# A change to a kernel

A Trainium2 kernel in Tile for eight cores. Each change is traced through the code before it is run; then its result is given, and at the end why.

## The inputs

From the reference program:

~~~python
D_MODEL = 1024
BATCH = 1
SEQ = 2048
DEPTH = 1
D_MIX = D_MODEL
A_HEADS = 4
A_HEAD_DIM = 128
A_WIDTH = A_HEADS * A_HEAD_DIM
SGU_CHUNK = 128
B_HEADS = 4
B_HEAD_V = 128
B_HEAD_K = 64
B_WIDTH_V = B_HEADS * B_HEAD_V
B_WIDTH_K = B_HEADS * B_HEAD_K
GATE_RANK = 16
GATE_TAU = 16.0
GLA_CHUNK = 64
OFF_U = 0
OFF_V = OFF_U + A_WIDTH
OFF_Q = OFF_V + A_WIDTH
OFF_K = OFF_Q + B_WIDTH_K
OFF_BV = OFF_K + B_WIDTH_K
OFF_G = OFF_BV + B_WIDTH_V
OFF_LR = OFF_G + B_WIDTH_V
D_IN = OFF_LR + GATE_RANK
D_FF = 2816
CONV_K = 3
EPS = 1e-6
kernel_name = "hybrid_sgu_gla_convffn_block"
_first_inputs = setup_float32
_narrow_inputs = setup_float32
~~~

The reference program's inputs, by name, type and shape, before any split over the cores:

~~~text
x: bfloat16 [1, 2048, 1024]
norm_mix_pre: bfloat16 [1, 1024]
w_in: bfloat16 [1, 1024, 2576]
sgu_ln_g: bfloat16 [1, 512]
sgu_ln_b: bfloat16 [1, 512]
sgu_w_s: bfloat16 [1, 4, 128, 128]
sgu_b: bfloat16 [1, 4, 128]
gla_w_gk: bfloat16 [1, 16, 256]
gla_b_gk: bfloat16 [1, 256]
gla_norm_g: bfloat16 [1, 128]
w_out: bfloat16 [1, 1024, 1024]
norm_mix_post: bfloat16 [1, 1024]
norm_ffn_pre: bfloat16 [1, 1024]
w_up: bfloat16 [1, 1024, 5632]
conv_w: bfloat16 [1, 3, 5632]
conv_b: bfloat16 [1, 5632]
w_down: bfloat16 [1, 2816, 1024]
norm_ffn_post: bfloat16 [1, 1024]
~~~

## The kernel

This version passes the check below. Parts that the changes do not touch are left out, as marked.

~~~python
import numpy as np
import concourse.bass as bass
import concourse.tile as tile
from concourse import mybir
from concourse.libnrt import (
    TRN2_NUM_CORES_PER_NODE,
    PhysicalAddress,
    get_dma_mask_from_physical,
    logical_to_physical_core_id,
)
BF = mybir.dt.bfloat16
F32 = mybir.dt.float32
I32 = mybir.dt.int32
ALU = mybir.AluOpType
AF = mybir.ActivationFunctionType
AX = mybir.AxisListType
ET = mybir.EngineType
NT = 2
P = 128
D = 1024
KO = 8
DFF = 2816
FT = 22
EPS = 1e-6
NW = 11
BIG = 1e18
NF = 3
def input_shard_spec():
    return {"x": (None, ("core_a", "core_b", "hbm"), None)}
def kernel(tc, ins, outs):
    nc = tc.nc
    PE, V, S, G, SY = nc.tensor, nc.vector, nc.scalar, nc.gpsimd, nc.sync
    groups = [list(range(8))]
    ins = {k: v[tuple([slice(None)] * len(v.shape))] for k, v in ins.items()}
    x_in = ins["x"][0]
    w_in = ins["w_in"][0].rearrange("(ko p) c -> p ko c", p=P)
# ... lines 37 to 48 left out
    with ExitStack() as es:
        cpool = es.enter_context(tc.sbuf_pool(name="const", bufs=1))
        wpool = es.enter_context(tc.sbuf_pool(name="w", bufs=NW))
        kpool = es.enter_context(tc.sbuf_pool(name="keep", bufs=1))
        pspool = es.enter_context(tc.psum_pool(name="ps", bufs=8))
        def ps(dt=F32, shape=(P, 512), nm="ps"):
            return pspool.tile(list(shape), dt, tag="ps", name=nm)
        es.enter_context(tc.manual_schedule(engines=None))
        x = kpool.tile([P, NT, D], BF, name="x")
        r0 = cpool.tile([16, P], BF, name="r0")
        wgk = cpool.tile([17, 256], BF, name="wgk")
        lrw = cpool.tile([P, KO, 16], BF, name="lrw")
        SY.dma_start(out=x[:, 0, :], in_=x_in[0:P, :])
        S.dma_start(out=r0[0:8, :], in_=ins["norm_mix_pre"][0].rearrange("(a b) -> a b", b=P))
        SY.dma_start(out=x[:, 1, :], in_=x_in[P:2 * P, :])
        S.dma_start(out=r0[8:16, :], in_=ins["norm_ffn_pre"][0].rearrange("(a b) -> a b", b=P))
        SY.dma_start(out=lrw[:], in_=w_in[:, :, 2560:2576])
# ... lines 66 to 74 left out
        wt = {}
        def load(i, after=None):
            kind, a = chunks[i]
            tl = wpool.tile([P, 4096], BF, tag="w", name=f"w{i}")
            dm = []
            if kind == "in":
                v = tl[:].rearrange("p (k c) -> p k c", k=8)
                n = 256 if i == 0 else 512
                for c in ((256, 0) if i == 0 else (0,)):
                    dm.append(SY.dma_start(out=v[:, :, c:c + n], in_=w_in[:, :, a + c:a + c + n]))
            elif kind == "out":
                v = tl[:].rearrange("p (k c) -> p k c", k=4)
                dm.append(SY.dma_start(out=v, in_=w_out[:, a:a + 4, :]))
            elif kind == "up":
                v = tl[:].rearrange("p (k h c) -> p k h c", k=8, h=2)
                for h in range(2):
                    dm.append(SY.dma_start(out=v[:, :, h, :],
                                           in_=w_up[:, :, h * DFF + a * 256:h * DFF + (a + 1) * 256]))
            else:
                n = min(4, FT - 4 * a)
                v = tl[:].rearrange("p (k c) -> p k c", k=4)
                dm.append(SY.dma_start(out=v[:, 0:n, :], in_=w_dn[:, 4 * a:4 * a + n, :]))
            wt[i] = v
            if after is not None:
                tc.add_manual_dep(dm[0].ins, after.ins.name,
                                  mybir.DependencyInfo(mybir.DependencyClass.Sync, mybir.DependencyReason.DATA),
                                  reason="the exchange goes ahead of this load")
        load(0)
        SY.dma_start(out=wgk[0:16, :], in_=ins["gla_w_gk"][0])
        SY.dma_start(out=wgk[16:17, :], in_=ins["gla_b_gk"])
        load(1)
        ws = cpool.tile([P, 4, P], BF, name="ws")
        SY.dma_start(out=ws[:], in_=ins["sgu_w_s"][0].rearrange("h t s -> t h s"))
        lng = cpool.tile([P, 512], BF, name="lng")
        SY.dma_start(out=lng[:], in_=ins["sgu_ln_g"].partition_broadcast(P))
        lnb = cpool.tile([P, 512], BF, name="lnb")
        SY.dma_start(out=lnb[:], in_=ins["sgu_ln_b"].partition_broadcast(P))
        load(2)
        pid = SY.partition_id()
        prev_s = cpool.tile([P, 24], F32, name="prev_s")
        SY.dma_start(out=prev_s[:], in_=prev_d[bass.ds(pid, 1), :, :].rearrange("o p f -> (o p) f"))
        load(3)
        bs = cpool.tile([1, 512], BF, name="bs")
        SY.dma_start(out=bs[:], in_=ins["sgu_b"].rearrange("o h t -> o (h t)"))
        gng = cpool.tile([1, P], BF, name="gng")
        SY.dma_start(out=gng[:], in_=ins["gla_norm_g"])
        cw = ins["conv_w"][0].rearrange("i (f c) -> i f c", c=P)
        r1 = cpool.tile([88, P], BF, name="r1")
        SY.dma_start(out=r1[:], in_=ins["conv_w"][0, 0:2, :].rearrange("i (f c) -> (i f) c", c=P))
        r2 = cpool.tile([88, P], BF, name="r2")
        SY.dma_start(out=r2[0:44, :], in_=cw[2])
        SY.dma_start(out=r2[44:88, :], in_=ins["conv_b"][0].rearrange("(f c) -> f c", c=P))
        load(4)
        epsc = cpool.tile([P, 1], F32, name="epsc")
        V.memset(epsc[:], EPS)
        ones_f = cpool.tile([P, P], BF, name="ones_f")
        V.memset(ones_f[:], 1.0)
        onesr = cpool.tile([P, P], F32, name="onesr")
        V.memset(onesr[:], 1.0)
        sp0 = cpool.tile([P, 1], F32, name="sp0")
        S.activation(sp0[:], epsc[:], AF.Softplus)
        ident = cpool.tile([P, P], BF, name="ident")
        G.affine_select(out=ident[:], in_=ones_f[:], pattern=[[-1, P]], compare_op=ALU.is_equal,
                        fill=0.0, base=0, channel_multiplier=1)
        nhalf = cpool.tile([P, 4], F32, name="nhalf")
        G.memset(nhalf[:], -0.5)
        lrT = cpool.tile([17, NT * P], BF, name="lrT")
        G.memset(lrT[:], 1.0)
        tri = cpool.tile([P, P], BF, name="tri")
        G.affine_select(out=tri[:], in_=ones_f[:], pattern=[[1, P]], compare_op=ALU.is_ge,
                        fill=0.0, base=0, channel_multiplier=-1)
        ea = es.enter_context(ExitStack())
        apool = ea.enter_context(tc.sbuf_pool(name="act", bufs=1))
        spool = ea.enter_context(tc.sbuf_pool(name="small", bufs=2))
        attnT = [apool.tile([P, 4, P], BF, name=f"attnT{t}") for t in range(NT)]
        uab = apool.tile([P, 2, 256], BF, name="uab")
        sinb = apool.tile([P, 2, 256], BF, name="sinb")
        rec = kpool.tile([P, 8, 130], I32, name="rec")
        recb = rec[:].bitcast(BF)
        hal = kpool.tile([P, 8, KO], I32, name="hal")
# ... lines 155 to 157 left out
        def keep_warm(n, dst):
            for _ in range(n):
                PE.matmul(dst[:, 0:P], ones_f[:], ones_f[:], start=True, stop=True)
        gcol = cpool.tile([P, 16], F32, name="gcol")
        gpre = gcol[:, 0:8]
        gffn = gcol[:, 8:16]
        hT = apool.tile([P, KO, NT * P], BF, name="hT")
        msx = kpool.tile([P, NT], F32, name="msx")
        xtp = {}
        def x_transpose(t):
            for g, (lo, hi) in enumerate(((0, 5), (5, 8))):
                tp = ps(BF, (P, 1024), f"xT{t}{g}")
                xtp[t, g] = tp[:].rearrange("p (k c) -> p k c", k=8)
                for k in range(lo, hi):
                    PE.transpose(xtp[t, g][:, k, :], x[:, t, k * P:(k + 1) * P], ident[:])
        def x_sq(t):
            junk = spool.tile([P, D], BF, tag="junk", name=f"junk{t}", bufs=1)
            S.activation(junk[:], x[:, t, :], AF.Square, scale=1.0 / 32, accum_out=msx[:, t:t + 1])
# ... lines 176 to 191 left out
        msxe = kpool.tile([P, NT], F32, name="msxe")
        V.tensor_scalar(msxe[:], msx[:], EPS, None, ALU.add)
        msx4 = kpool.tile([P, NT], F32, name="msx4")
        V.tensor_scalar(msx4[:], msxe[:], 4.0, None, ALU.mult)
        rs = kpool.tile([P, NT], F32, name="rs")
        G.tensor_tensor(rs[:], msxe[:], nhalf[:, 0:NT], ALU.pow)
        dg = spool.tile([P, NT, P], F32, name="dg", bufs=1)
        for t in range(NT):
            V.tensor_scalar(dg[:, t, :], ident[:], rs[:, t:t + 1], None, ALU.mult)
        rsh = kpool.tile([P, NT], F32, name="rsh")
# ... lines 202 to 213 left out
        def qk(dst, m, off):
            for k in range(KO):
                PE.matmul(dst[:, m * 256:(m + 1) * 256], wqk[:, k, off + m * P:off + (m + 1) * P], hT[:, k, :],
                          start=k == 0, stop=k == KO - 1)
# ... lines 218 to 221 left out
        rsb = apool.tile([P, 256], F32, name="rsb")
# ... lines 223 to 229 left out
        gk = apool.tile([P, NT, 256], BF, name="gk")
        S.activation(gk[:].rearrange("p t f -> p (t f)"), pg[:], AF.Softplus, scale=-1.0)
        S.activation(sp0[:], gk[:, 0, 0:1], AF.Exp, scale=-1.0)
        kT = apool.tile([P, 4, P], BF, name="kT")
# ... lines 234 to 242 left out
        bT = apool.tile([P, 4, P], F32, name="bT")
        V.tensor_copy(bT[:].rearrange("p a i -> p (a i)"), pb[:])
        nb = apool.tile([P, 6], F32, name="nb")
# ... lines 246 to 248 left out
        ed = apool.tile([P, 6, P], BF, name="ed")
# ... lines 250 to 252 left out
        pd = apool.tile([P, 4], F32, name="pd")
        pay = apool.tile([P, 130], I32, name="pay")
# ... lines 255 to 258 left out
        qT = apool.tile([P, 4, P], BF, name="qT")
        V.scalar_tensor_tensor(qT[:].rearrange("p (m t) i -> p m (t i)", m=2),
                               pq[:].rearrange("p (m n) -> p m n", m=2), 0.125, rsb2, ALU.mult, ALU.mult)
        kdT = apool.tile([P, 6, P], BF, name="kdT")
# ... lines 263 to 266 left out
        for b in range(4):
            n = 32 * (b + 1)
            dk = spool.tile([P, 4, n], F32, tag=f"dk{b}", name=f"dk{b}", bufs=1)
            G.tensor_tensor(dk[:], bT[:, :, 0:n], cen[:, :, b, 15:16].to_broadcast([P, 4, n]), ALU.subtract)
            dks.append(dk)
        vb = apool.tile([P, NT, 512], BF, name="vb")
        pkd = ps(BF, (P, 1024), "pkd")
        kd = apool.tile([P, 6, P], BF, name="kd")
        def vb_mm(t):
            pv = ps(nm=f"pv{t}")
            for k in range(KO):
                PE.matmul(pv[:], hT[:, k, t * P:(t + 1) * P], wt[1][:, k, :], start=k == 0, stop=k == KO - 1)
            S.activation(vb[:, t, :], pv[:], AF.Copy, scale=rs[:, t:t + 1])
# ... lines 280 to 284 left out
        dq = apool.tile([P, 4, P], F32, name="dq")
# ... lines 286 to 288 left out
        eb = apool.tile([P, 4, P], BF, name="eb")
# ... lines 290 to 294 left out
        va = apool.tile([P, NT, 512], BF, name="va")
        pva = [None, None]
        def va_mm(t, lo, hi):
            if lo == 0:
                pva[t] = ps(nm=f"pva{t}")
            for k in range(lo, hi):
                PE.matmul(pva[t][:], hT[:, k, t * P:(t + 1) * P], wt[2][:, k, :], start=k == 0, stop=k == KO - 1)
        qi = apool.tile([P, 4, P], BF, name="qi")
        V.tensor_tensor(qi[:], qT[:], eb[:], ALU.mult)
        qg = apool.tile([P, 2, P], BF, name="qg")
        for m in range(2):
            G.tensor_scalar(qg[:, m, :], qi[:, 2 * m + 1, :], pd[:, 2 * m:2 * m + 1], None, ALU.mult)
        qc = apool.tile([P, 4, P], BF, name="qc")
        V.scalar_tensor_tensor(qc[:], dq[:], BIG, qT[:], ALU.min, ALU.mult)
        kc = [apool.tile([P, 4, 32 * (b + 1)], BF, name=f"kc{b}") for b in range(4)]
        def kc_op(b):
            V.scalar_tensor_tensor(kc[b][:], dks[b][:], BIG, kT[:, :, 0:32 * (b + 1)], ALU.min, ALU.mult)
# ... lines 312 to 322 left out
        def head_of(t_, s):
            return t_[s * 64:(s + 1) * 64, :].rearrange("p (m s v) -> p m s v", m=2, s=2)[:, :, s, :]
# ... lines 325 to 329 left out
        load(5, after=sent1)
        load(6)
        load(7)
        gpost = cpool.tile([P, D], BF, name="gpost")
        SY.dma_start(out=gpost[:], in_=ins["norm_mix_post"].partition_broadcast(P))
        gfpost = cpool.tile([P, D], BF, name="gfpost")
        SY.dma_start(out=gfpost[:], in_=ins["norm_ffn_post"].partition_broadcast(P))
        for i in range(8, NW):
            load(i)
        S.activation(dks[3][:], dks[3][:], AF.Exp, scale=1.0 / 16)
        for s in range(2):
            S.activation(uab[s * 64:(s + 1) * 64, :, s * P:(s + 1) * P], head_of(pU, s), AF.Copy)
        S.activation(sp0[:], dks[3][:, 0, 0:1], AF.Gelu)
        for b in range(4):
            kc_op(b)
        cwT = cpool.tile([P, 2, 88], F32, name="cwT")
        pc = ps(BF, (P, 1024), "pc")
        for i, r in enumerate((r1, r2)):
            PE.transpose(pc[:, i * 88:(i + 1) * 88], r[:], ident[0:88, 0:88])
        PE.transpose(pc[:, 176:177], gng[:], ident[0:1, 0:1])
        V.tensor_copy(cwT[:].rearrange("p a f -> p (a f)"), pc[:, 0:176])
        gngc = cpool.tile([P, 1], F32, name="gngc")
        V.tensor_copy(gngc[:], pc[:, 176:177])
        pws = ps(BF, (P, 1024), "pws")
        wsT = cpool.tile([P, 4, P], BF, name="wsT")
        for h in range(4):
            PE.transpose(pws[:, h * P:(h + 1) * P], ws[:, h, :], ident[:])
        V.tensor_tensor(wsT[:], pws[:, 0:512].rearrange("p (h t) -> p h t", h=4),
                        tri[:].unsqueeze(1).to_broadcast([P, 4, P]), ALU.mult)
        vgs, vst = {}, {}
        def va_gelu(t):
            vgs[t] = spool.tile([P, 512], F32, tag="vg", name=f"vg{t}", bufs=3)
            vs = vst[t] = spool.tile([P, 4], F32, tag="vs", name=f"vs{t}")
            S.activation(vgs[t][:], pva[t][:], AF.Gelu, scale=rs[:, t:t + 1], accum_out=vs[:, 0:1])
            V.tensor_scalar(vs[:, 1:2], vs[:, 0:1], -1.0 / 512, None, ALU.mult)
            vj = spool.tile([P, 512], BF, tag="vj", name=f"vj{t}", bufs=1)
            S.activation(vj[:], vgs[t][:], AF.Square, bias=vs[:, 1:2], accum_out=vs[:, 2:3])
        def va_norm(t):
            vs = vst[t]
            V.tensor_scalar(vs[:, 2:3], vs[:, 2:3], 1.0 / 512, EPS, ALU.mult, ALU.add)
            G.tensor_tensor(vs[:, 3:4], vs[:, 2:3], nhalf[:, 0:1], ALU.pow)
        vos = {}
        def va_out(t):
            vs = vst[t]
            vn = spool.tile([P, 512], BF, tag="vn", name=f"vn{t}", bufs=2)
            V.tensor_scalar(vn[:], vgs[t][:], vs[:, 1:2], vs[:, 3:4], ALU.add, ALU.mult)
            vo = vos[t] = spool.tile([P, 512], BF, tag="vo", name=f"vo{t}", bufs=2)
            V.tensor_tensor(vo[:], vn[:], lng[:], ALU.mult)
        def va_add(t):
            V.tensor_tensor(va[:, t, :], vos[t][:], lnb[:], ALU.add)
        uT = apool.tile([P, NT, 4, P], BF, name="uT")
        pus, us = {}, {}
        def u_mm(t):
            pus[t] = ps(nm=f"puT{t}")
            for m in range(4):
                for k in range(KO):
                    PE.matmul(pus[t][:, m * P:(m + 1) * P], wt[3][:, k, m * P:(m + 1) * P],
                              hT[:, k, t * P:(t + 1) * P], start=k == 0, stop=k == KO - 1)
        def u_gelu(t):
            us[t] = spool.tile([P, 4, P], F32, tag="vg", name=f"us{t}", bufs=3)
            V.tensor_tensor(us[t][:], pus[t][:].rearrange("p (m i) -> p m i", m=4),
                            rsb[:, t * P:(t + 1) * P].unsqueeze(1).to_broadcast([P, 4, P]), ALU.mult)
            S.activation(uT[:, t, :, :], us[t][:], AF.Gelu)
        pavs = {}
        def attn_mm(t):
            pavs[t] = [ps(nm=f"pa{t}{s}")[:, 0:256].rearrange("p (m i) -> p m i", m=2) for s in range(2)]
            for b in range(4):
                n = 32 * (b + 1)
                for m in range(2):
                    for s in range(2):
                        pr = slice(s * 64, (s + 1) * 64)
                        PE.matmul(pavs[t][s][0:n, m, 32 * b:32 * b + 32], kc[b][pr, 2 * m + t, :],
                                  qc[pr, 2 * m + t, 32 * b:32 * b + 32], start=True, stop=True)
        def attn_mask(t, pieces=range(8)):
            av = attnT[t][:].rearrange("p (m s) i -> p m s i", s=2)
            for b, s in ((i // 2, i % 2) for i in pieces):
                    n = 32 * (b + 1)
                    V.tensor_tensor(av[0:n, :, s, 32 * b:32 * b + 32], pavs[t][s][0:n, :, 32 * b:32 * b + 32],
                                    tri[0:n, 32 * b:32 * b + 32].unsqueeze(1).to_broadcast([n, 2, 32]), ALU.mult)
        sg = apool.tile([P, NT, 512], BF, name="sg")
        pgos, ths = {}, {}
        def g_mm(t, lo, hi):
            if lo == 0:
                pgos[t] = ps(nm=f"pgo{t}")
            for k in range(lo, hi):
                PE.matmul(pgos[t][:], hT[:, k, t * P:(t + 1) * P], wt[4][:, k, :], start=k == 0, stop=k == KO - 1)
        def g_tanh(t):
            ths[t] = spool.tile([P, 512], F32, tag="vg", name=f"th{t}", bufs=3)
            S.activation(ths[t][:], pgos[t][:], AF.Tanh, scale=rsh[:, t:t + 1])
        def g_gate(t):
            V.scalar_tensor_tensor(sg[:, t, :], ths[t][:], 1.0, pgos[t][:], ALU.add, ALU.mult)
        oT = apool.tile([P, KO, NT * P], BF, name="oT")
        pzs, pos, orr, obs = {}, {}, {}, {}
        def z_mm(t):
            pz = pzs[t] = ps(nm=f"pz{t}")
            PE.matmul(pz[:], ones_f[0:1, :], bs[0:1, :], start=True, stop=False)
            for h in range(4):
                PE.matmul(pz[:, h * P:(h + 1) * P], va[:, t, h * P:(h + 1) * P], wsT[:, h, :], start=False, stop=h == 3)
        def z_out(t):
            V.tensor_tensor(oT[:, 0:4, t * P:(t + 1) * P], pzs[t][:].rearrange("p (h i) -> p h i", h=4),
                            uT[:, t, :, :], ALU.mult)
        def po_mm(t):
            po = pos[t] = ps(nm=f"po{t}")
            for h in range(4):
                PE.matmul(po[:, h * P:(h + 1) * P], attnT[t][:, h, :], vb[:, t, h * P:(h + 1) * P],
                          start=h == 0, stop=False)
            for m in range(2):
                dst = po[:, m * 256:(m + 1) * 256]
                if t == 1:
                    PE.matmul(dst, qi[:, 2 * m + 1, :], uab[:, m, :], start=False, stop=False)
                    PE.matmul(dst, qg[:, m, :], sinb[:, m, :], start=False, stop=m == 1)
                else:
                    PE.matmul(dst, qi[:, 2 * m, :], sinb[:, m, :], start=False, stop=m == 1)
        def po_norm(t):
            oss = spool.tile([P, 4], F32, tag="oss", name=f"oss{t}")
            for h in range(4):
                osq = spool.tile([P, P], BF, tag="osq", name=f"osq{t}{h}")
                S.activation(osq[:], pos[t][:, h * P:(h + 1) * P], AF.Square, scale=128 ** -0.5, accum_out=oss[:, h:h + 1])
            oa = spool.tile([P, 4], F32, tag="oa", name=f"oa{t}")
            orr[t] = spool.tile([P, 4], F32, tag="orr", name=f"orr{t}")
            V.tensor_scalar(oa[:], oss[:], EPS, msx4[:, t:t + 1], ALU.add, ALU.mult)
            G.tensor_tensor(orr[t][:], oa[:], nhalf[:], ALU.pow)
        def gla_ob(t):
            o1 = spool.tile([P, 512], BF, tag="o1", name=f"o1{t}")
            for h in range(4):
                S.activation(o1[:, h * P:(h + 1) * P], pos[t][:, h * P:(h + 1) * P], AF.Copy, scale=orr[t][:, h:h + 1])
            ob = obs[t] = spool.tile([P, 512], BF, tag="ob", name=f"ob{t}", bufs=2)
            V.tensor_tensor(ob[:], o1[:], sg[:, t, :], ALU.mult)
        pots = {}
        def pot_alloc(t):
            pots[t] = ps(BF, (P, 1024), f"pot{t}")
        def gla_tail(t):
            for h in range(4):
                PE.transpose(pots[t][:, h * P:(h + 1) * P], obs[t][:, h * P:(h + 1) * P], ident[:])
            for q in range(2):
                S.activation(oT[:, 4 + 2 * q:6 + 2 * q, t * P:(t + 1) * P],
                             pots[t][:, q * 256:(q + 1) * 256].rearrange("p (h i) -> p h i", h=2), AF.Copy, scale=gngc[:])
        x1 = kpool.tile([P, NT, D], F32, name="x1")
        m2 = kpool.tile([P, NT, D], BF, name="m2")
        h2T = kpool.tile([P, KO, 2 + NT * P], BF, name="h2T")
        pm = {0: [None, None], 1: [None, None]}
        def out_mm(t, half, n):
            if half == 0:
                pm[t][n] = ps(nm=f"pm{t}{n}")
            for k in range(4):
                PE.matmul(pm[t][n][:], oT[:, 4 * half + k, t * P:(t + 1) * P], wt[5 + half][:, k, n * 512:(n + 1) * 512],
                          start=half == 0 and k == 0, stop=half == 1 and k == 3)
        mn = [kpool.tile([P, 16], F32, name=f"mn{t}") for t in range(NT)]
        dgs = [[kpool.tile([P, P], BF, name=f"dg{t}{i}") for i in range(2)] for t in range(NT)]
        def mix_sq(t, n):
            jj = spool.tile([P, 512], BF, tag="jj", name=f"j{t}{n}", bufs=1)
            S.activation(jj[:], pm[t][n][:], AF.Square, scale=1.0 / 32, accum_out=mn[t][:, n:n + 1])
        def mix_r(t):
            a = mn[t]
            V.scalar_tensor_tensor(a[:, 2:3], a[:, 0:1], EPS, a[:, 1:2], ALU.add, ALU.add)
            G.tensor_tensor(a[:, 3:4], a[:, 2:3], nhalf[:, 0:1], ALU.pow)
        def mix_m2(t, n):
            c = slice(n * 512, (n + 1) * 512)
            V.tensor_tensor(m2[:, t, c], pm[t][n][:], gpost[:, c], ALU.mult)
            jj = spool.tile([P, 512], BF, tag="jd", name=f"jd{t}{n}", bufs=1)
            S.activation(jj[:], m2[:, t, c], AF.Square, scale=1.0 / 32, accum_out=mn[t][:, 5 + 2 * n:6 + 2 * n])
        def mix_c(t, n):
            c = slice(n * 512, (n + 1) * 512)
            jj = spool.tile([P, 512], BF, tag="jc", name=f"jc{t}{n}", bufs=1)
            V.scalar_tensor_tensor(jj[:], m2[:, t, c], 2.0 / D, x[:, t, c], ALU.mult, ALU.mult,
                                   accum_out=mn[t][:, 4 + 2 * n:5 + 2 * n])
        def mix_diag(t):
            a = mn[t]
            r = a[:, 3:4]
            V.tensor_tensor(a[:, 8:10], a[:, 4:6], a[:, 6:8], ALU.add)
            V.tensor_scalar(a[:, 10:11], a[:, 9:10], r, a[:, 8:9], ALU.mult, ALU.add)
            V.tensor_scalar(a[:, 11:12], a[:, 10:11], r, msxe[:, t:t + 1], ALU.mult, ALU.add)
            V.tensor_scalar(a[:, 13:14], a[:, 11:12], EPS, None, ALU.max)
            G.tensor_tensor(a[:, 12:13], a[:, 13:14], nhalf[:, 0:1], ALU.pow)
            V.tensor_scalar(dgs[t][0][:], ident[:], a[:, 12:13], None, ALU.mult)
            V.tensor_scalar(dgs[t][1][:], ident[:], a[:, 12:13], r, ALU.mult, ALU.mult)
        h2ps = {}
        def h2_mm(t):
            for g in range(2):
                tp = h2ps[t, g] = ps(nm=f"h2T{t}{g}")
                for k in range(4 * g, 4 * g + 4):
                    d = tp[:, (k % 4) * P:(k % 4 + 1) * P]
                    PE.matmul(d, x[:, t, k * P:(k + 1) * P], dgs[t][0][:], start=True, stop=False)
                    PE.matmul(d, m2[:, t, k * P:(k + 1) * P], dgs[t][1][:], start=False, stop=True)
        def h2_out(t):
            for k in range(4):
                S.activation(h2T[:, k, 2 + t * P:2 + (t + 1) * P], h2ps[t, 0][:, k * P:(k + 1) * P], AF.Copy,
                             scale=gcol[:, 8 + k:9 + k])
            V.tensor_tensor(h2T[:, 4:8, 2 + t * P:2 + (t + 1) * P], h2ps[t, 1][:].rearrange("p (k c) -> p k c", k=4),
                            gffn[:, 4:8].unsqueeze(2).to_broadcast([P, 4, P]), ALU.mult)
        va_gelu(1)
        va_mm(0, 0, 8)
# ... lines 522 to 525 left out
        decm = spool.tile([P, 2, 8], F32, name="decm")
        pvb = prev_s[:, 0:8].unsqueeze(1).to_broadcast([P, 2, 8])
        recd = rec[:].bitcast(F32)[:, :, 128:130]
        V.tensor_tensor(decm[:], recd.rearrange("p r m -> p m r"), pvb, ALU.mult)
        attn_mask(0, (0,))
        V.tensor_tensor(decm[:], decm[:], prev_s[:, 8:16].unsqueeze(1).to_broadcast([P, 2, 8]), ALU.add)
        suf = spool.tile([P, 2, 8], F32, name="suf")
        V.memset(suf[:, :, 7:8], 1.0)
        for m in range(2):
            V.tensor_tensor_scan(suf[:, m, 0:7][:, ::-1], decm[:, m, 1:8][:, ::-1], onesr[:, 0:7], 1.0, ALU.mult, ALU.mult)
        va_norm(1)
        swm = spool.tile([P, 2, 8], F32, name="swm")
        V.tensor_tensor(swm[:], suf[:], pvb, ALU.mult)
        sp_ = apool.tile([P, 7, P], F32, name="sp_")
        G.tensor_tensor(sp_[:], recb[:, 0:7, P:2 * P], swm[:, 1, 0:7].unsqueeze(2).to_broadcast([P, 7, P]), ALU.mult)
        G.tensor_tensor(sp_[:, 0:3, :], sp_[:, 0:3, :], sp_[:, 3:6, :], ALU.add)
        G.tensor_tensor(sp_[:, 0, :], sp_[:, 0, :], sp_[:, 6, :], ALU.add)
        G.tensor_tensor(sp_[:, 0, :], sp_[:, 0, :], sp_[:, 1, :], ALU.add)
        for s in range(2):
            pr = slice(s * 64, (s + 1) * 64)
            G.tensor_tensor(sinb[pr, 1, s * P:(s + 1) * P], sp_[pr, 0, :], sp_[pr, 2, :], ALU.add)
        sin = apool.tile([P, P], F32, name="sin")
        attn_mask(0, (1,))
        V.tensor_scalar(sin[:], recb[:, 0, 0:P], swm[:, 0, 0:1], None, ALU.mult)
        attn_mask(0, (2,))
        for r in range(1, 6):
            V.scalar_tensor_tensor(sin[:], recb[:, r, 0:P], swm[:, 0, r:r + 1], sin[:], ALU.mult, ALU.add)
            attn_mask(0, (r + 2,))
        for s in range(2):
            pr = slice(s * 64, (s + 1) * 64)
            V.scalar_tensor_tensor(sinb[pr, 0, s * P:(s + 1) * P], recb[pr, 6, 0:P], swm[pr, 0, 6:7], sin[pr, :],
                                   ALU.mult, ALU.add)
        u_mm(1)
        u_gelu(1)
        g_mm(1, 0, 8)
        g_tanh(1)
        po_mm(1)
        po_norm(1)
        va_out(1)
        va_add(1)
        va_norm(0)
        g_gate(1)
        u_mm(0)
        z_mm(1)
        z_out(1)
        u_gelu(0)
        gla_ob(1)
        va_out(0)
        va_add(0)
        po_mm(0)
        po_norm(0)
        g_mm(0, 0, 8)
        g_tanh(0)
        g_gate(0)
        out_mm(1, 0, 0)
        pot_alloc(1)
        gla_tail(1)
        out_mm(1, 0, 1)
        z_mm(0)
        z_out(0)
        gla_ob(0)
        out_mm(1, 1, 0)
        mix_sq(1, 0)
        mix_m2(1, 0)
        mix_c(1, 0)
        out_mm(1, 1, 1)
        mix_sq(1, 1)
        mix_r(1)
        mix_m2(1, 1)
        mix_c(1, 1)
        out_mm(0, 0, 0)
        pot_alloc(0)
        gla_tail(0)
        out_mm(0, 0, 1)
        mix_diag(1)
        out_mm(0, 1, 0)
        mix_sq(0, 0)
        mix_m2(0, 0)
        h2_mm(1)
        h2_out(1)
        out_mm(0, 1, 1)
        hp = kpool.tile([P, KO], I32, name="hp")
        V.tensor_copy(hp[:].bitcast(BF).rearrange("p (k c) -> p k c", k=KO), h2T[:, :, 2 * P:2 * P + 2])
        cc.remote_dma_broadcast_einops(hal[:], hp[:], remote_sem=hsem, repeat="R p f -> S p R f")
        sent2 = cc.last_trigger
        cc.wait_inc(hsem, 16, acquire=[hal[:]])
        ccx.close()
        load(NW, after=sent2)
        for i in range(NW + 1, NW + 7):
            load(i)
        mix_sq(0, 1)
        mix_r(0)
        mix_m2(0, 1)
        mix_c(0, 0)
        mix_c(0, 1)
        mix_diag(0)
        NN = NT * P
        pps = {}
        def up(f, lo, hi, first, last):
            c, o = 7 + f // 2, (f % 2) * P
            for h in range(2):
                if (f, h) not in pps:
                    pps[f, h] = ps(nm=f"up{f}_{h}")
                for k in range(KO):
                    PE.matmul(pps[f, h][:, lo:hi], wt[c][:, k, h, o:o + P], h2T[:, k, lo:hi],
                              start=first and k == 0, stop=last and k == KO - 1)
        for f in range(NF):
            up(f, 2 + P, 2 + NN, True, False)
        h2_mm(0)
        h2_out(0)
        S.activation(sp0[:], msxe[:, 0:1], AF.Gelu_apprx_tanh)
        halb = hal[:].bitcast(BF)
        ht = kpool.tile([P, 16, 8], F32, name="ht")
        V.tensor_tensor(ht[:], halb.rearrange("p r c -> p c r"), prev_s[:, 16:24].unsqueeze(1).to_broadcast([P, 16, 8]),
                        ALU.mult)
        hr = kpool.tile([P, 16], F32, name="hr")
        V.tensor_reduce(hr[:], ht[:], AX.X, ALU.add)
        V.tensor_copy(h2T[:, :, 0:2], hr[:].rearrange("p (k c) -> p k c", c=2))
        for t in (1, 0):
            G.tensor_scalar(x1[:, t, :], m2[:, t, :], mn[t][:, 3:4], None, ALU.mult)
            G.tensor_tensor(x1[:, t, :], x1[:, t, :], x[:, t, :], ALU.add)
        ea.close()
        apool = es.enter_context(tc.sbuf_pool(name="ffn", bufs=1, reuse_waits="tile"))
        spool = es.enter_context(tc.sbuf_pool(name="small2", bufs=3, reuse_waits="tile"))
        aT = apool.tile([P, FT, NN], BF, name="aT")
        fin = [apool.tile([P, 7, D], BF, name=f"fin{t}") for t in range(NT)]
        ge_in = {}
        def gate(f):
            res = ge_in.pop(f)
            ge = spool.tile([P, NN], BF, tag="ge", name=f"ge{f}", bufs=3)
            S.activation(ge[:], res[0][:], AF.Gelu_apprx_tanh)
            V.tensor_tensor(aT[:, f, :], ge[:], res[1][:], ALU.mult)
        for f in range(FT):
            res = []
            up(f, 0, 2 + (P if f < NF else NN), f >= NF, True)
            for h in range(2):
                col = h * FT + f
                pp = pps[f, h]
                y0 = spool.tile([P, NN], F32, tag="y0", name=f"y0_{f}_{h}", bufs=4)
                S.activation(y0[:], pp[:, 2:NN + 2], AF.Identity, bias=cwT[:, 1, 44 + col:45 + col],
                             scale=cwT[:, 1, col:col + 1])
                y1 = spool.tile([P, NN], F32, tag="y1", name=f"y1_{f}_{h}", bufs=4)
                V.scalar_tensor_tensor(y1[:], pp[:, 1:NN + 1], cwT[:, 0, 44 + col:45 + col], y0[:], ALU.mult, ALU.add)
                y2 = spool.tile([P, NN], BF, tag="y2", name=f"y2_{f}_{h}", bufs=6)
                V.scalar_tensor_tensor(y2[:], pp[:, 0:NN], cwT[:, 0, col:col + 1], y1[:], ALU.mult, ALU.add)
                res.append(y2)
            ge_in[f] = res
# ... lines 673 to 676 left out
        gate(FT - 1)
        cc = ccx.enter_context(tc.collective(replica_groups=groups, shared_outs=[f_[:] for f_ in fin], sems=8))
        outv = out.rearrange("(r t p) d -> t p r d", t=NT, p=P)
        arrivals = [[(0, list(range(1, 8)))], [(r, [r]) for r in (1, 3, 5, 4, 7, 2, 6)]]
        def gather_rank0(t, src):
            for arm in tc.SwitchCoreId([ET.Pool, ET.SP], n=2 * TRN2_NUM_CORES_PER_NODE):
                node = arm.node_id_4 & 1
                rank = arm.logical % 8
                base = arm.logical - rank
                def phys(r):
                    return logical_to_physical_core_id(base + r, node, trn_type="TRN2")
                dst = phys(0)
                if rank == 0:
                    SY.dma_start(out=outv[t][:, 0, :], in_=src[:])
                    cc.wait_entry_barrier(synchronizes=[fin[t][:]])
                    for sem, rs_ in arrivals[t]:
                        n = sum(bin(get_dma_mask_from_physical(phys(r), dst)).count("1") for r in rs_)
                        part = fin[t][:, rs_[0] - 1:rs_[-1], :]
                        cc.wait_inc(cc.sems[sem], n, acquire=[part])
                        SY.dma_start(out=outv[t][:, rs_[0]:rs_[-1] + 1, :], in_=part)
                else:
                    pa = PhysicalAddress.from_phys(dst)
                    cc.remote_dma(fin[t][:, rank - 1, :], src[:], remote_sem=cc.sems[[s for s, rs_ in arrivals[t] if rank in rs_][0]], pid=pa.pnc, routing_id=pa.rid,
                                  dma_engine_mask=get_dma_mask_from_physical(phys(rank), dst))
        def ffn_norm(t, pmt, ot):
            a = spool.tile([P, 4], F32, tag="na", name=f"fa{t}")
            m2 = spool.tile([P, D], F32, tag="m2", name=f"fm2{t}", bufs=2)
            for n in range(2):
                jj = spool.tile([P, 512], BF, tag="jj", name=f"fj{t}{n}", bufs=1)
                S.activation(jj[:], pmt[n][:], AF.Square, scale=1.0 / 32, accum_out=a[:, n:n + 1])
                if n == 1:
                    V.scalar_tensor_tensor(a[:, 2:3], a[:, 0:1], EPS, a[:, 1:2], ALU.add, ALU.add)
                    G.tensor_tensor(a[:, 3:4], a[:, 2:3], nhalf[:, 0:1], ALU.pow)
                V.tensor_tensor(m2[:, n * 512:(n + 1) * 512], pmt[n][:], gfpost[:, n * 512:(n + 1) * 512], ALU.mult)
            rr = a[:, 3:4]
            for c, e in ((slice(0, 512), V), (slice(512, 1024), V)):
                e.scalar_tensor_tensor(ot[:, c], m2[:, c], rr, x1[:, t, c], ALU.mult, ALU.add)
        for t in range(NT):
            pd_ = [ps(nm=f"pdn{t}{n}") for n in range(2)]
            for n in range(2):
                for f in range(FT):
                    PE.matmul(pd_[n][:], aT[:, f, t * P:(t + 1) * P], wt[18 + f // 4][:, f % 4, n * 512:(n + 1) * 512],
                              start=f == 0, stop=f == FT - 1)
            ot = apool.tile([P, D], BF, name=f"ot{t}")
            ffn_norm(t, pd_, ot)
            gather_rank0(t, ot)
        ccx.close()
~~~

## The check

Each version is built for the chip and then run in the instruction-level simulator with its race detector on. The run must end, and the outputs must be finite and agree with the reference within bounds. A version can fail by a data race, a semaphore race, a deadlock, NaN or inf, wrong values, a read of memory that it has not written, or a refusal by the build. The simulator fills memory that was never written with NaN and refuses most reads of bytes that still belong to an earlier tile. Tile gives a tile its slot at its first write; tiles of one tag take their slots in the order in which the code first writes them, while other ready work may be reordered; a deadlock over slots is found when the kernel is built.

## Change 1, to the kernel above

~~~diff
--- before.py
+++ after.py
@@ -25,6 +25,7 @@
 NW = 11
 BIG = 1e18
 NF = 3
+CS = ((0, 512), (512, 768), (768, 1024))
 def input_shard_spec():
     return {"x": (None, ("core_a", "core_b", "hbm"), None)}
 def kernel(tc, ins, outs):
@@ -358,15 +359,16 @@
                         tri[:].unsqueeze(1).to_broadcast([P, 4, P]), ALU.mult)
         vgs, vst = {}, {}
         def va_gelu(t):
-            vgs[t] = spool.tile([P, 512], F32, tag="vg", name=f"vg{t}", bufs=3)
-            vs = vst[t] = spool.tile([P, 4], F32, tag="vs", name=f"vs{t}")
+            vgs[t] = spool.tile([P, 512], F32, tag="vg", name=f"vg{t}", bufs=2)
+            vs = vst[t] = spool.tile([P, 5], F32, tag="vs", name=f"vs{t}")
             S.activation(vgs[t][:], pva[t][:], AF.Gelu, scale=rs[:, t:t + 1], accum_out=vs[:, 0:1])
+            V.tensor_scalar(vs[:, 4:5], vs[:, 0:1], -512 ** -1.5, None, ALU.mult)
             V.tensor_scalar(vs[:, 1:2], vs[:, 0:1], -1.0 / 512, None, ALU.mult)
             vj = spool.tile([P, 512], BF, tag="vj", name=f"vj{t}", bufs=1)
-            S.activation(vj[:], vgs[t][:], AF.Square, bias=vs[:, 1:2], accum_out=vs[:, 2:3])
+            S.activation(vj[:], vgs[t][:], AF.Square, bias=vs[:, 4:5], scale=512 ** -0.5, accum_out=vs[:, 2:3])
         def va_norm(t):
             vs = vst[t]
-            V.tensor_scalar(vs[:, 2:3], vs[:, 2:3], 1.0 / 512, EPS, ALU.mult, ALU.add)
+            V.tensor_scalar(vs[:, 2:3], vs[:, 2:3], EPS, None, ALU.add)
             G.tensor_tensor(vs[:, 3:4], vs[:, 2:3], nhalf[:, 0:1], ALU.pow)
         vos = {}
         def va_out(t):
@@ -386,7 +388,7 @@
                     PE.matmul(pus[t][:, m * P:(m + 1) * P], wt[3][:, k, m * P:(m + 1) * P],
                               hT[:, k, t * P:(t + 1) * P], start=k == 0, stop=k == KO - 1)
         def u_gelu(t):
-            us[t] = spool.tile([P, 4, P], F32, tag="vg", name=f"us{t}", bufs=3)
+            us[t] = spool.tile([P, 4, P], F32, tag="us", name=f"us{t}", bufs=1)
             V.tensor_tensor(us[t][:], pus[t][:].rearrange("p (m i) -> p m i", m=4),
                             rsb[:, t * P:(t + 1) * P].unsqueeze(1).to_broadcast([P, 4, P]), ALU.mult)
             S.activation(uT[:, t, :, :], us[t][:], AF.Gelu)
@@ -414,7 +416,7 @@
             for k in range(lo, hi):
                 PE.matmul(pgos[t][:], hT[:, k, t * P:(t + 1) * P], wt[4][:, k, :], start=k == 0, stop=k == KO - 1)
         def g_tanh(t):
-            ths[t] = spool.tile([P, 512], F32, tag="vg", name=f"th{t}", bufs=3)
+            ths[t] = spool.tile([P, 512], F32, tag="th", name=f"th{t}", bufs=1)
             S.activation(ths[t][:], pgos[t][:], AF.Tanh, scale=rsh[:, t:t + 1])
         def g_gate(t):
             V.scalar_tensor_tensor(sg[:, t, :], ths[t][:], 1.0, pgos[t][:], ALU.add, ALU.mult)
@@ -467,42 +469,51 @@
         x1 = kpool.tile([P, NT, D], F32, name="x1")
         m2 = kpool.tile([P, NT, D], BF, name="m2")
         h2T = kpool.tile([P, KO, 2 + NT * P], BF, name="h2T")
-        pm = {0: [None, None], 1: [None, None]}
+        pm = {0: [None] * 3, 1: [None] * 3}
         def out_mm(t, half, n):
+            lo, hi = CS[n]
             if half == 0:
-                pm[t][n] = ps(nm=f"pm{t}{n}")
+                pm[t][n] = ps(nm=f"pm{t}{n}")[:, 0:hi - lo]
             for k in range(4):
-                PE.matmul(pm[t][n][:], oT[:, 4 * half + k, t * P:(t + 1) * P], wt[5 + half][:, k, n * 512:(n + 1) * 512],
+                PE.matmul(pm[t][n], oT[:, 4 * half + k, t * P:(t + 1) * P], wt[5 + half][:, k, lo:hi],
                           start=half == 0 and k == 0, stop=half == 1 and k == 3)
         mn = [kpool.tile([P, 16], F32, name=f"mn{t}") for t in range(NT)]
         dgs = [[kpool.tile([P, P], BF, name=f"dg{t}{i}") for i in range(2)] for t in range(NT)]
         def mix_sq(t, n):
-            jj = spool.tile([P, 512], BF, tag="jj", name=f"j{t}{n}", bufs=1)
-            S.activation(jj[:], pm[t][n][:], AF.Square, scale=1.0 / 32, accum_out=mn[t][:, n:n + 1])
+            lo, hi = CS[n]
+            jj = spool.tile([P, hi - lo], BF, tag=f"jj{min(n, 1)}", name=f"j{t}{n}", bufs=1)
+            S.activation(jj[:], pm[t][n], AF.Square, scale=1.0 / 32, accum_out=mn[t][:, n:n + 1])
         def mix_r(t):
             a = mn[t]
-            V.scalar_tensor_tensor(a[:, 2:3], a[:, 0:1], EPS, a[:, 1:2], ALU.add, ALU.add)
-            G.tensor_tensor(a[:, 3:4], a[:, 2:3], nhalf[:, 0:1], ALU.pow)
+            V.scalar_tensor_tensor(a[:, 3:4], a[:, 0:1], EPS, a[:, 1:2], ALU.add, ALU.add)
+            V.tensor_tensor(a[:, 15:16], a[:, 2:3], a[:, 3:4], ALU.add)
+            G.tensor_tensor(a[:, 10:11], a[:, 15:16], nhalf[:, 0:1], ALU.pow)
         def mix_m2(t, n):
-            c = slice(n * 512, (n + 1) * 512)
-            V.tensor_tensor(m2[:, t, c], pm[t][n][:], gpost[:, c], ALU.mult)
-            jj = spool.tile([P, 512], BF, tag="jd", name=f"jd{t}{n}", bufs=1)
-            S.activation(jj[:], m2[:, t, c], AF.Square, scale=1.0 / 32, accum_out=mn[t][:, 5 + 2 * n:6 + 2 * n])
+            lo, hi = CS[n]
+            V.tensor_tensor(m2[:, t, lo:hi], pm[t][n], gpost[:, lo:hi], ALU.mult)
+        def mix_d(t, n):
+            lo, hi = CS[n]
+            jj = spool.tile([P, hi - lo], BF, tag=f"jd{min(n, 1)}", name=f"jd{t}{n}", bufs=1)
+            S.activation(jj[:], m2[:, t, lo:hi], AF.Square, scale=1.0 / 32, accum_out=mn[t][:, 5 + 2 * n:6 + 2 * n])
         def mix_c(t, n):
-            c = slice(n * 512, (n + 1) * 512)
-            jj = spool.tile([P, 512], BF, tag="jc", name=f"jc{t}{n}", bufs=1)
-            V.scalar_tensor_tensor(jj[:], m2[:, t, c], 2.0 / D, x[:, t, c], ALU.mult, ALU.mult,
+            lo, hi = CS[n]
+            jj = spool.tile([P, hi - lo], BF, tag=f"jc{min(n, 1)}", name=f"jc{t}{n}", bufs=1)
+            V.scalar_tensor_tensor(jj[:], m2[:, t, lo:hi], 2.0 / D, x[:, t, lo:hi], ALU.mult, ALU.mult,
                                    accum_out=mn[t][:, 4 + 2 * n:5 + 2 * n])
+        def mix_r2(t):
+            a = mn[t]
+            V.tensor_tensor(a[:, 11:12], a[:, 10:11], a[:, 10:11], ALU.mult)
         def mix_diag(t):
             a = mn[t]
-            r = a[:, 3:4]
-            V.tensor_tensor(a[:, 8:10], a[:, 4:6], a[:, 6:8], ALU.add)
-            V.tensor_scalar(a[:, 10:11], a[:, 9:10], r, a[:, 8:9], ALU.mult, ALU.add)
-            V.tensor_scalar(a[:, 11:12], a[:, 10:11], r, msxe[:, t:t + 1], ALU.mult, ALU.add)
-            V.tensor_scalar(a[:, 13:14], a[:, 11:12], EPS, None, ALU.max)
-            G.tensor_tensor(a[:, 12:13], a[:, 13:14], nhalf[:, 0:1], ALU.pow)
-            V.tensor_scalar(dgs[t][0][:], ident[:], a[:, 12:13], None, ALU.mult)
-            V.tensor_scalar(dgs[t][1][:], ident[:], a[:, 12:13], r, ALU.mult, ALU.mult)
+            r = a[:, 10:11]
+            jr = spool.tile([P, 3, 2], F32, tag="jr", name=f"jr{t}")
+            V.scalar_tensor_tensor(jr[:], a[:, 4:10].rearrange("p (n c) -> p n c", c=2), 1.0,
+                                   a[:, 10:12].unsqueeze(1).to_broadcast([P, 3, 2]), ALU.mult, ALU.mult,
+                                   accum_out=a[:, 12:13])
+            V.tensor_scalar(a[:, 13:14], a[:, 12:13], msxe[:, t:t + 1], EPS, ALU.add, ALU.max)
+            G.tensor_tensor(a[:, 14:15], a[:, 13:14], nhalf[:, 0:1], ALU.pow)
+            V.tensor_scalar(dgs[t][0][:], ident[:], a[:, 14:15], None, ALU.mult)
+            V.tensor_scalar(dgs[t][1][:], ident[:], a[:, 14:15], r, ALU.mult, ALU.mult)
         h2ps = {}
         def h2_mm(t):
             for g in range(2):
@@ -533,7 +544,6 @@
         V.memset(suf[:, :, 7:8], 1.0)
         for m in range(2):
             V.tensor_tensor_scan(suf[:, m, 0:7][:, ::-1], decm[:, m, 1:8][:, ::-1], onesr[:, 0:7], 1.0, ALU.mult, ALU.mult)
-        va_norm(1)
         swm = spool.tile([P, 2, 8], F32, name="swm")
         V.tensor_tensor(swm[:], suf[:], pvb, ALU.mult)
         sp_ = apool.tile([P, 7, P], F32, name="sp_")
@@ -544,6 +554,8 @@
         for s in range(2):
             pr = slice(s * 64, (s + 1) * 64)
             G.tensor_tensor(sinb[pr, 1, s * P:(s + 1) * P], sp_[pr, 0, :], sp_[pr, 2, :], ALU.add)
+        va_norm(1)
+        va_norm(0)
         sin = apool.tile([P, P], F32, name="sin")
         attn_mask(0, (1,))
         V.tensor_scalar(sin[:], recb[:, 0, 0:P], swm[:, 0, 0:1], None, ALU.mult)
@@ -556,47 +568,56 @@
             V.scalar_tensor_tensor(sinb[pr, 0, s * P:(s + 1) * P], recb[pr, 6, 0:P], swm[pr, 0, 6:7], sin[pr, :],
                                    ALU.mult, ALU.add)
         u_mm(1)
-        u_gelu(1)
         g_mm(1, 0, 8)
         g_tanh(1)
-        po_mm(1)
-        po_norm(1)
+        u_gelu(1)
         va_out(1)
         va_add(1)
-        va_norm(0)
         g_gate(1)
         u_mm(0)
         z_mm(1)
+        po_mm(1)
+        po_norm(1)
+        va_out(0)
+        va_add(0)
         z_out(1)
         u_gelu(0)
+        po_mm(0)
+        g_mm(0, 0, 8)
+        z_mm(0)
         gla_ob(1)
-        va_out(0)
-        va_add(0)
-        po_mm(0)
+        z_out(0)
         po_norm(0)
-        g_mm(0, 0, 8)
+        out_mm(1, 0, 0)
         g_tanh(0)
+        pot_alloc(1)
+        out_mm(1, 0, 1)
+        gla_tail(1)
         g_gate(0)
-        out_mm(1, 0, 0)
-        pot_alloc(1)
-        gla_tail(1)
-        out_mm(1, 0, 1)
-        z_mm(0)
-        z_out(0)
         gla_ob(0)
+        out_mm(1, 0, 2)
         out_mm(1, 1, 0)
         mix_sq(1, 0)
         mix_m2(1, 0)
-        mix_c(1, 0)
         out_mm(1, 1, 1)
         mix_sq(1, 1)
+        out_mm(1, 1, 2)
+        mix_m2(1, 1)
+        pot_alloc(0)
+        mix_sq(1, 2)
+        gla_tail(0)
+        mix_c(1, 0)
         mix_r(1)
-        mix_m2(1, 1)
+        mix_m2(1, 2)
+        mix_d(1, 0)
         mix_c(1, 1)
+        mix_d(1, 1)
+        mix_r2(1)
+        mix_d(1, 2)
+        mix_c(1, 2)
         out_mm(0, 0, 0)
-        pot_alloc(0)
-        gla_tail(0)
         out_mm(0, 0, 1)
+        out_mm(0, 0, 2)
         mix_diag(1)
         out_mm(0, 1, 0)
         mix_sq(0, 0)
@@ -604,6 +625,7 @@
         h2_mm(1)
         h2_out(1)
         out_mm(0, 1, 1)
+        out_mm(0, 1, 2)
         hp = kpool.tile([P, KO], I32, name="hp")
         V.tensor_copy(hp[:].bitcast(BF).rearrange("p (k c) -> p k c", k=KO), h2T[:, :, 2 * P:2 * P + 2])
         cc.remote_dma_broadcast_einops(hal[:], hp[:], remote_sem=hsem, repeat="R p f -> S p R f")
@@ -614,26 +636,30 @@
         for i in range(NW + 1, NW + 7):
             load(i)
         mix_sq(0, 1)
+        mix_m2(0, 1)
+        mix_sq(0, 2)
         mix_r(0)
-        mix_m2(0, 1)
+        mix_m2(0, 2)
+        mix_d(0, 0)
         mix_c(0, 0)
+        mix_d(0, 1)
         mix_c(0, 1)
+        mix_r2(0)
+        mix_d(0, 2)
+        mix_c(0, 2)
         mix_diag(0)
         NN = NT * P
         pps = {}
-        def up(f, lo, hi, first, last):
+        def up(f, lo, hi, first, last, halves=(0, 1)):
             c, o = 7 + f // 2, (f % 2) * P
-            for h in range(2):
+            for h in halves:
                 if (f, h) not in pps:
                     pps[f, h] = ps(nm=f"up{f}_{h}")
                 for k in range(KO):
                     PE.matmul(pps[f, h][:, lo:hi], wt[c][:, k, h, o:o + P], h2T[:, k, lo:hi],
                               start=first and k == 0, stop=last and k == KO - 1)
         for f in range(NF):
-            up(f, 2 + P, 2 + NN, True, False)
-        h2_mm(0)
-        h2_out(0)
-        S.activation(sp0[:], msxe[:, 0:1], AF.Gelu_apprx_tanh)
+            up(f, 2 + P, 2 + NN, True, False, (0, 1) if f < NF - 1 else (0,))
         halb = hal[:].bitcast(BF)
         ht = kpool.tile([P, 16, 8], F32, name="ht")
         V.tensor_tensor(ht[:], halb.rearrange("p r c -> p c r"), prev_s[:, 16:24].unsqueeze(1).to_broadcast([P, 16, 8]),
@@ -641,8 +667,12 @@
         hr = kpool.tile([P, 16], F32, name="hr")
         V.tensor_reduce(hr[:], ht[:], AX.X, ALU.add)
         V.tensor_copy(h2T[:, :, 0:2], hr[:].rearrange("p (k c) -> p k c", c=2))
+        h2_mm(0)
+        up(NF - 1, 2 + P, 2 + NN, True, False, (1,))
+        h2_out(0)
+        S.activation(sp0[:], msxe[:, 0:1], AF.Gelu_apprx_tanh)
         for t in (1, 0):
-            G.tensor_scalar(x1[:, t, :], m2[:, t, :], mn[t][:, 3:4], None, ALU.mult)
+            G.tensor_scalar(x1[:, t, :], m2[:, t, :], mn[t][:, 10:11], None, ALU.mult)
             G.tensor_tensor(x1[:, t, :], x1[:, t, :], x[:, t, :], ALU.add)
         ea.close()
         apool = es.enter_context(tc.sbuf_pool(name="ffn", bufs=1, reuse_waits="tile"))
@@ -677,9 +707,9 @@
         gate(FT - 1)
         cc = ccx.enter_context(tc.collective(replica_groups=groups, shared_outs=[f_[:] for f_ in fin], sems=8))
         outv = out.rearrange("(r t p) d -> t p r d", t=NT, p=P)
-        arrivals = [[(0, list(range(1, 8)))], [(r, [r]) for r in (1, 3, 5, 4, 7, 2, 6)]]
+        arrivals = [[(0, list(range(1, 8)))], [(r, [r]) for r in (1, 5, 4, 3, 2, 7, 6)]]
         def gather_rank0(t, src):
-            for arm in tc.SwitchCoreId([ET.Pool, ET.SP], n=2 * TRN2_NUM_CORES_PER_NODE):
+            for arm in tc.SwitchCoreId([ET.Pool, ET.SP, ET.Activation][:2 + t], n=2 * TRN2_NUM_CORES_PER_NODE):
                 node = arm.node_id_4 & 1
                 rank = arm.logical % 8
                 base = arm.logical - rank
@@ -689,33 +719,34 @@
                 if rank == 0:
                     SY.dma_start(out=outv[t][:, 0, :], in_=src[:])
                     cc.wait_entry_barrier(synchronizes=[fin[t][:]])
-                    for sem, rs_ in arrivals[t]:
+                    for i, (sem, rs_) in enumerate(arrivals[t]):
                         n = sum(bin(get_dma_mask_from_physical(phys(r), dst)).count("1") for r in rs_)
                         part = fin[t][:, rs_[0] - 1:rs_[-1], :]
                         cc.wait_inc(cc.sems[sem], n, acquire=[part])
-                        SY.dma_start(out=outv[t][:, rs_[0]:rs_[-1] + 1, :], in_=part)
+                        e = S if i % 2 else SY
+                        e.dma_start(out=outv[t][:, rs_[0]:rs_[-1] + 1, :], in_=part)
                 else:
                     pa = PhysicalAddress.from_phys(dst)
                     cc.remote_dma(fin[t][:, rank - 1, :], src[:], remote_sem=cc.sems[[s for s, rs_ in arrivals[t] if rank in rs_][0]], pid=pa.pnc, routing_id=pa.rid,
                                   dma_engine_mask=get_dma_mask_from_physical(phys(rank), dst))
         def ffn_norm(t, pmt, ot):
-            a = spool.tile([P, 4], F32, tag="na", name=f"fa{t}")
-            m2 = spool.tile([P, D], F32, tag="m2", name=f"fm2{t}", bufs=2)
-            for n in range(2):
-                jj = spool.tile([P, 512], BF, tag="jj", name=f"fj{t}{n}", bufs=1)
-                S.activation(jj[:], pmt[n][:], AF.Square, scale=1.0 / 32, accum_out=a[:, n:n + 1])
+            a = spool.tile([P, 8], F32, tag="na", name=f"fa{t}")
+            fm = spool.tile([P, D], F32, tag="m2", name=f"fm{t}", bufs=2)
+            for n, (lo, hi) in enumerate(CS):
+                jj = spool.tile([P, hi - lo], BF, tag="jj", name=f"fj{t}{n}", bufs=1)
+                S.activation(jj[:], pmt[n], AF.Square, scale=1.0 / 32, accum_out=a[:, n:n + 1])
                 if n == 1:
-                    V.scalar_tensor_tensor(a[:, 2:3], a[:, 0:1], EPS, a[:, 1:2], ALU.add, ALU.add)
-                    G.tensor_tensor(a[:, 3:4], a[:, 2:3], nhalf[:, 0:1], ALU.pow)
-                V.tensor_tensor(m2[:, n * 512:(n + 1) * 512], pmt[n][:], gfpost[:, n * 512:(n + 1) * 512], ALU.mult)
-            rr = a[:, 3:4]
-            for c, e in ((slice(0, 512), V), (slice(512, 1024), V)):
-                e.scalar_tensor_tensor(ot[:, c], m2[:, c], rr, x1[:, t, c], ALU.mult, ALU.add)
+                    V.scalar_tensor_tensor(a[:, 3:4], a[:, 0:1], EPS, a[:, 1:2], ALU.add, ALU.add)
+                V.tensor_tensor(fm[:, lo:hi], pmt[n], gfpost[:, lo:hi], ALU.mult)
+            V.tensor_tensor(a[:, 5:6], a[:, 2:3], a[:, 3:4], ALU.add)
+            G.tensor_tensor(a[:, 4:5], a[:, 5:6], nhalf[:, 0:1], ALU.pow)
+            for c in (slice(0, 512), slice(512, 1024)):
+                V.scalar_tensor_tensor(ot[:, c], fm[:, c], a[:, 4:5], x1[:, t, c], ALU.mult, ALU.add)
         for t in range(NT):
-            pd_ = [ps(nm=f"pdn{t}{n}") for n in range(2)]
-            for n in range(2):
+            pd_ = [ps(nm=f"pdn{t}{n}")[:, 0:hi - lo] for n, (lo, hi) in enumerate(CS)]
+            for n, (lo, hi) in enumerate(CS):
                 for f in range(FT):
-                    PE.matmul(pd_[n][:], aT[:, f, t * P:(t + 1) * P], wt[18 + f // 4][:, f % 4, n * 512:(n + 1) * 512],
+                    PE.matmul(pd_[n], aT[:, f, t * P:(t + 1) * P], wt[18 + f // 4][:, f % 4, lo:hi],
                               start=f == 0, stop=f == FT - 1)
             ot = apool.tile([P, D], BF, name=f"ot{t}")
             ffn_norm(t, pd_, ot)
~~~

### Trace

1. The hunks in order.
 - `CS = ((0, 512), (512, 768), (768, 1024))` is a new constant.
 - `va_gelu`/`va_norm`: tag `vg` goes from 3 to 2 bufs, `vs` widens to 5 columns, and the variance is scaled inside the Square.
 - `u_gelu` and `g_tanh` take tags `us` and `th` with one buf each.
 - `out_mm` and the `mix_*` helpers work on three column pieces. `mn` columns are renumbered, `mix_d` and `mix_r2` are new, and `mix_diag` uses a new `jr` tile.
 - `va_norm(1)` and `va_norm(0)` move.
 - The main call order is rearranged, which changes tag `ps` lifetimes.
 - `up` gets `halves`; `h2_mm(0)`/`h2_out(0)` move behind the halo arithmetic.
 - `x1` reads `mn` column 10.
 - The last gather adds the Activation engine, alternates DMA issuers and permutes arrivals.
 - `ffn_norm` and the down matmuls use three pieces.

2. Variance. `-512 ** -1.5` parses as -(512^-1.5), so column 4 holds -mean/√512. The Square gets `scale=512 ** -0.5`, and ScalarE computes func(scale·in+bias), so each term is (x-mean)²/512. The accumulated column 2 is the variance, and `va_norm` adds EPS. Column 1, still -mean, feeds `va_out`. The bias is a [P,1] F32 operand. Values agree.

3. Does `va_norm(0)` run before `vst[0]` exists? `va_gelu(0)` is not printed; lines 522 to 525 are left out. Every line from `decm` to the old `va_norm(0)` is printed and contains no `va_gelu(0)`, yet the old code needed it. It therefore lies in those left-out lines, ahead of the new place. `va_out(1)` and `va_out(0)` come after both norms. Closed.

4. Can tags `vg`, `us`, `th` starve? `vg` has two printed users, vg1 and vg0, for two slots. `us1` is last read by the Gelu in `u_gelu(1)`, ahead of `u_gelu(0)`. `th1` is last read in `g_gate(1)`, ahead of `g_tanh(0)`. Each second tile waits only on an earlier instruction.

5. Producers in the new order.
 - `z_mm(1)` follows `va_add(1)`; `z_out(1)` follows `u_gelu(1)`.
 - `po_mm(1)` follows the `sinb` writes.
 - `gla_ob(1)` follows `po_norm(1)` and `g_gate(1)`.
 - `z_mm(0)` follows `va_add(0)`; `z_out(0)` follows `u_gelu(0)`.
 - `gla_ob(0)` follows `po_norm(0)` and `g_gate(0)`.
 - `out_mm(1, 0, *)` reads `oT[:, 0:4]` after `z_out(1)`; `out_mm(1, 1, *)` follows `gla_tail(1)`; `out_mm(0, 1, *)` follows `gla_tail(0)`.
 No consumer precedes its producer.

6. PSUM: does the new order need more than eight slots of `ps`? Counting printed tiles after the last `attn_mask(0, ...)`:
 - puT1, pgo1: 2. `u_gelu(1)` and `g_gate(1)` bring it to 0.
 - puT0, pz1, po1: 3. `z_out(1)` and `u_gelu(0)` leave po1.
 - po0, pgo0, pz0 make 4. `gla_ob(1)` and `z_out(0)` leave po0, pgo0.
 - pm10, pm11 make 4; pot1 makes 5 and is released inside `gla_tail(1)`. It is created before pm11 but first written after it, and the slot goes by first write.
 - `g_gate(0)` and `gla_ob(0)` leave two; pm12 makes 3; pot0 comes late, at most 3 live.
 - pm00, pm01, pm02: 3; `mix_m2(0, 0)` leaves two; h2T10 and h2T11 make 4.
 - The prefill opens up0_0, up0_1, up1_0, up1_1, up2_0: 5. `h2_mm(0)` makes 7, up2_1 makes 8. `h2_out(0)` frees two before f=3 needs two.
 The peak is exactly eight, with no ninth first write before a release.

7. Accumulation flags. Each pm or pdn piece is a slice of its own `ps` tile, hence its own bank, so interleaved open groups do not clear each other's bits. The piece widths are 512, 256 and 256, each within one bank. In `out_mm`, start is at half 0, k 0, and stop at half 1, k 3. For up2_1, `first=True` gives start on columns 130:258 and clears the whole bank; the later pass on 0:130 then overwrites and adds, as the Trainium skill's PSUM page says of clear bits. In `h2_mm` nothing changed.

8. `mn` columns. `mix_sq` writes 0, 1, 2. `mix_r`: column 3 = c0+EPS+c1, column 15 = c2+c3, column 10 = r. All three `mix_sq(1, n)` precede `mix_r(1)`, and likewise for t=0. `mix_c` writes 4, 6, 8 and `mix_d` writes 5, 7, 9; `mix_r2` writes 11 = r². Both call lists contain every n before `mix_diag`, including `mix_m2(0, 0)` earlier, so columns 4:12 are all written.

9. `mix_diag` values. The view (n c) of 4:10 multiplied by (r, r²) and summed gives r·Σc + r²·Σd, which is the old column 10·r without msxe. Then `msxe` is added and the result is clamped at EPS. Column 14 is the rsqrt; both diagonals use 14, and the second also uses r. The operands are SBUF F32, three-dimensional with one zero step. Is the accumulator summed over both free dims? The engine streams the pattern element by element and its accumulator is per partition, so the natural result is all six products. The Trainium skill does not state the multi-dim case explicitly, so this stays a small residual. The accumulator column 12 is outside the inputs 4:12, and its reader comes later with a Tile dependency.

10. Tags `jj0/jj1`, `jd0/jd1`, `jc0/jc1`: n=1 and n=2 share one 256-wide slot. Each tile is only a junk output of one instruction, so reuse waits only on that instruction. In `small2`, tag `jj` holds 512- and 256-wide tiles, sized to the maximum.

11. Space. Growth in `small` is 2048 (vg/us/th) + 1536 (junk) + 64 (jr) = 3648 bytes. Printed tiles after the change: const 13792, keep 26848, weights 90112, act 44128, small 31424, together 206304 of about 212992 usable. That leaves about 6,600 for any tiles in left-out lines; those lines cannot be summed. Printed lines show no overflow.

12. Halo move. `ht` reads `hal`, guarded by the earlier `cc.wait_inc(hsem, 16, acquire=[hal[:]])`. The send reads `hp` from `h2_out(1)`, before any of the moved code, so no core's send waits on its own halo reads. Writing `h2T[:, :, 0:2]` is disjoint from columns 130:258 read by the prefill. `h2_out(0)` writes 2:130 before the main `up` pass reads 0:130. Weight loads 11 to 17 reuse chunks 0 to 6, whose last reader `out_mm(0, 1, 2)` precedes the loads in the code.

13. Gather. For t=0 the engine list slices to Pool and SP; its single arrival has i=0, so only SY issues. For t=1 the list has three engines, and i=1, 3, 5 issue from S, which is in the switch. Could S's DMA read `part` before arrival? `cc.wait_inc(..., acquire=[part])` makes Tile treat that slice as produced there, and the S DMA reads the same slice, so it gets a wait. Sender and receiver look up one semaphore per rank from the same `arrivals`, so the permutation changes only the order of waits; counts are still computed per r. The output rows are disjoint. S issues no compute afterwards, and an ACT DMA was already used for `r0`.

14. `ffn_norm`: n=1 forms column 3; after the loop, column 5 = c2+c3 and column 4 = r. `fm` is fully covered by 0:512, 512:768 and 768:1024 before the two half-width final operations. Each pd piece is closed by f=21. Six pdn tiles at most are live over both t.

15. Weighing. No step ended in a fault. The riskiest access is the ACT-issued read of `fin[1]`, closed by `acquire=[part]` plus Activation in the switch list. The tightest count is PSUM at eight, closed by `h2_out(0)` before f=3. Residuals are any unseen SBUF tiles and the 3-D accumulator. The forecast is a pass.

Verdict before the run: it passes the check (chance of passing: 83 in 100).

### Result

The version passed the check.

## Why change 1 passed

A near version deadlocked:

~~~text
concourse.bass_interp.DeadlockException: Deadlock detected!
Tile us1_633 (needed by I-634, InstTensorTensor from kernel.py::392) is waiting for a slot of tag 'vg' of pool 'small' (bufs=3); all of that tag's slots are held by th1_631, vg0_545, vg1_485.
If the tiles on a line above must be live at the same time, raise bufs= for their tag or give some of them another tag.
Core 0, ins I-635, InstActivation from kernel.py::394 deadlocked waiting for instruction I-634, InstTensorTensor from kernel.py::392 to complete in instruction I-635
[cut]
~~~

From that version to this one:

~~~diff
--- before.py
+++ after.py
@@ -360,5 +360,5 @@
         vgs, vst = {}, {}
         def va_gelu(t):
-            vgs[t] = spool.tile([P, 512], F32, tag="vg", name=f"vg{t}", bufs=3)
+            vgs[t] = spool.tile([P, 512], F32, tag="vg", name=f"vg{t}", bufs=2)
             vs = vst[t] = spool.tile([P, 5], F32, tag="vs", name=f"vs{t}")
             S.activation(vgs[t][:], pva[t][:], AF.Gelu, scale=rs[:, t:t + 1], accum_out=vs[:, 0:1])
@@ -389,5 +389,5 @@
                               hT[:, k, t * P:(t + 1) * P], start=k == 0, stop=k == KO - 1)
         def u_gelu(t):
-            us[t] = spool.tile([P, 4, P], F32, tag="vg", name=f"us{t}", bufs=3)
+            us[t] = spool.tile([P, 4, P], F32, tag="us", name=f"us{t}", bufs=1)
             V.tensor_tensor(us[t][:], pus[t][:].rearrange("p (m i) -> p m i", m=4),
                             rsb[:, t * P:(t + 1) * P].unsqueeze(1).to_broadcast([P, 4, P]), ALU.mult)
@@ -417,5 +417,5 @@
                 PE.matmul(pgos[t][:], hT[:, k, t * P:(t + 1) * P], wt[4][:, k, :], start=k == 0, stop=k == KO - 1)
         def g_tanh(t):
-            ths[t] = spool.tile([P, 512], F32, tag="vg", name=f"th{t}", bufs=3)
+            ths[t] = spool.tile([P, 512], F32, tag="th", name=f"th{t}", bufs=1)
             S.activation(ths[t][:], pgos[t][:], AF.Tanh, scale=rsh[:, t:t + 1])
         def g_gate(t):
~~~

The easiest place to break was the rotation of the SBUF tag `vg`. After the reorder, `g_tanh(1)` runs before `u_gelu(1)`, while vg1 and vg0 both stay live until `va_out(1)` and `va_out(0)`, which come later in the code. In the near version all of these tiles share `vg` with `bufs=3`. vg1, vg0 and th1 fill it, and the message names exactly those three as holders while us1 waits.

Every release lies behind us1. th1 is freed by `g_gate(1)` and vg1 by `va_out(1)`, both Vector instructions issued after us1's multiply. That multiply is itself on Vector under `manual_schedule`, so program order likely closes the cycle; the message prints the waiting tile with the instruction that needs it, the slot holders and the waiting activation, but not the queue order.

The passing version gives the pair their own tags, `tag="us"` and `tag="th"`, one slot each, and leaves `vg` to vg1 and vg0 with `bufs=2`. us1 then needs no release. The second us and th tiles wait only on `u_gelu(1)`'s Gelu and `g_gate(1)`, which come earlier.

In the original, `u_gelu(1)` preceded `g_tanh(1)`, so us1 took the third slot and its own Gelu released it to th1; `va_out(1)` preceded `g_gate(1)`, and `va_out(0)` came before `g_tanh(0)`.

The trace in hindsight. The forecast was right. Step 4 decided it: separate slots, and each second tile waits only on an earlier instruction. It did not say that the old shared tag would deadlock under the new order.

Step 6 holds in code order: pm10, pm11 and pm12 are 3, and `mix_m2(1, 0)` and `mix_m2(1, 1)` retire pm10 and pm11 before `gla_tail(0)` first writes pot0, so only pm12 is open beside it. The peak of eight comes later, at up2_1.

Step 3 rested on left-out lines, and step 11's total could not be completed. The pass settles both, and the three-dimensional accumulator doubt of step 9 as the check models it; a chip run is not run.

To carry over. When calls are reordered on in-order queues, replay each shared tag's first writes and last reads: a tile's slot must be released by an instruction that does not sit behind that tile's own first write.
